# Selection rounds spread over attention heads, with tidying of semaphore names, wait helpers and the pool evacuation path

A Trainium2 kernel in raw Bass, reviewed for correctness before it was run.

## The reference

~~~python
import math
import jax, jax.numpy as jnp
from jax import lax
import numpy as np
D_MODEL = 1024
BATCH = 1
SEQ = 2048
DEPTH = 1
PLE_DIM = 256
HEAD_DIM = 64
ATTN_HEADS = 8
KV_HEADS = 2
ATTN_WIDTH = ATTN_HEADS * HEAD_DIM
IDX_HEADS = 4
IDX_DIM = 64
TOPK_MAX = 256
Q_BLOCK = 128
POOL_WINDOWS = (2, 4, 8, 16)
POOL_GROUPS = len(POOL_WINDOWS)
POOL_WIDTH = D_MODEL - ATTN_WIDTH
POOL_GROUP_DIM = POOL_WIDTH // POOL_GROUPS
MIX_WIDTH = ATTN_WIDTH + POOL_WIDTH
D_FF = 4 * D_MODEL
ROPE_THETA = 500000.0
ROT_DIM = HEAD_DIM // 4
EPS = 1e-6
ATTN_SCALE = HEAD_DIM ** -0.5
IDX_SCALE = IDX_DIM ** -0.5
IN_WIDTHS = (ATTN_HEADS * HEAD_DIM,
             KV_HEADS * HEAD_DIM,
             KV_HEADS * HEAD_DIM,
             IDX_HEADS * IDX_DIM,
             IDX_DIM,
             IDX_HEADS,
             POOL_WIDTH)
IN_WIDTH = sum(IN_WIDTHS)
IN_SPLITS = tuple(int(v) for v in np.cumsum(IN_WIDTHS)[:-1])
kernel_name = "hybrid_dsa_pool_parallel_block"
def rmsnorm(x, g):
    xf = x.astype(jnp.float32)
    y = xf * lax.rsqrt(jnp.mean(xf * xf, axis=-1, keepdims=True) + EPS)
    return (y * g.astype(jnp.float32)).astype(x.dtype)
def rope_tables(positions):
    inv_freq = ROPE_THETA ** (-jnp.arange(0, ROT_DIM, 2, dtype=jnp.float32) / ROT_DIM)
    ang = positions.astype(jnp.float32)[..., None] * inv_freq
    return jnp.cos(ang)[:, :, None, :], jnp.sin(ang)[:, :, None, :]
def rope_partial(x, cos, sin):
    half = ROT_DIM // 2
    x1, x2, rest = x[..., :half], x[..., half:ROT_DIM], x[..., ROT_DIM:]
    c, s = cos.astype(x.dtype), sin.astype(x.dtype)
    return jnp.concatenate([x1 * c - x2 * s, x2 * c + x1 * s, rest], axis=-1)
def dsa_attention(q, k, v, q_idx, k_idx, w_idx):
    B, S, H, Dh = q.shape
    G = k.shape[2]
    R = H // G
    n_keep = min(TOPK_MAX, S // 4)
    nb = S // Q_BLOCK
    key_pos = jnp.arange(S)
    q_pos = key_pos.reshape(nb, Q_BLOCK)
    gather = jax.vmap(lambda table, idx: table[idx])
    def to_blocks(a):
        return a.reshape((B, nb, Q_BLOCK) + a.shape[2:]).swapaxes(0, 1)
    def block(args):
        qb, qib, wb, tq = args
        logits = jnp.einsum('bqhd,bsd->bqhs', qib, k_idx).astype(jnp.float32) * IDX_SCALE
        score = jnp.einsum('bqh,bqhs->bqs', wb.astype(jnp.float32), jax.nn.relu(logits))
        causal = key_pos[None, :] <= tq[:, None]
        score = jnp.where(causal[None], score, -jnp.inf)
        _, sel = lax.top_k(score, n_keep)
        valid = sel <= tq[None, :, None]
        kg = gather(k, sel)
        vg = gather(v, sel)
        qg = qb.reshape(B, Q_BLOCK, G, R, Dh)
        s = jnp.einsum('bqgrd,bqkgd->bqgrk', qg, kg).astype(jnp.float32) * ATTN_SCALE
        s = jnp.where(valid[:, :, None, None, :], s, -jnp.inf)
        pr = jax.nn.softmax(s, axis=-1).astype(vg.dtype)
        o = jnp.einsum('bqgrk,bqkgd->bqgrd', pr, vg)
        return o.reshape(B, Q_BLOCK, H * Dh)
    out = lax.map(block, (to_blocks(q), to_blocks(q_idx), to_blocks(w_idx), q_pos))
    return out.swapaxes(0, 1).reshape(B, S, H * Dh)
def pool_mixer(u, w_grp, scale):
    B, S, C = u.shape
    ug = u.reshape(B, S, POOL_GROUPS, POOL_GROUP_DIM)
    csum = jnp.cumsum(ug.astype(jnp.float32), axis=1)
    t = jnp.arange(S)
    means = []
    for g, w in enumerate(POOL_WINDOWS):
        cg = csum[:, :, g]
        lag = jnp.pad(cg, ((0, 0), (w, 0), (0, 0)))[:, :S]
        cnt = jnp.minimum(t + 1, w).astype(jnp.float32)[None, :, None]
        means.append((cg - lag) / cnt)
    mean = jnp.stack(means, axis=2)
    r = (mean - ug.astype(jnp.float32)).astype(u.dtype)
    y = jnp.einsum('bsgc,gcd->bsgd', r, w_grp)
    return y.reshape(B, S, C) * scale
def setup_inputs(seed: int = 0) -> dict:
    key = jax.random.key(seed)
    ks = jax.random.split(key, 20)
    f32 = jnp.float32
    def nrm(k, shape, fan_in):
        return jax.random.normal(k, shape, f32) * (fan_in ** -0.5)
    def gain(k, n):
        return 1.0 + 0.05 * jax.random.normal(k, (DEPTH, n), f32)
    x = jax.random.normal(ks[0], (BATCH, SEQ, D_MODEL), f32)
    p = jax.random.normal(ks[1], (DEPTH, BATCH, SEQ, PLE_DIM), f32)
    offset = jax.random.randint(ks[2], (BATCH, 1), 0, 4096, dtype=jnp.int32)
    positions = (offset + jnp.arange(SEQ, dtype=jnp.int32)[None, :]).astype(jnp.int32)
    return {
        "x": x,
        "p": p,
        "positions": positions,
        "g_mix_pre": gain(ks[3], D_MODEL),
        "w_in": nrm(ks[4], (DEPTH, D_MODEL, IN_WIDTH), D_MODEL),
        "w_pool": nrm(ks[5], (DEPTH, POOL_GROUPS, POOL_GROUP_DIM, POOL_GROUP_DIM), POOL_GROUP_DIM),
        "pool_scale": 1.0 + 0.1 * jax.random.normal(ks[6], (DEPTH, POOL_WIDTH), f32),
        "w_o": nrm(ks[7], (DEPTH, MIX_WIDTH, D_MODEL), MIX_WIDTH),
        "g_mix_post": gain(ks[8], D_MODEL),
        "g_mlp_pre": gain(ks[9], D_MODEL),
        "w_up": nrm(ks[10], (DEPTH, D_MODEL, D_FF), D_MODEL),
        "w_down": nrm(ks[11], (DEPTH, D_FF, D_MODEL), D_FF),
        "g_mlp_post": gain(ks[12], D_MODEL),
        "w_ple_gate": nrm(ks[13], (DEPTH, D_MODEL, D_MODEL), D_MODEL),
        "w_ple_proj": nrm(ks[14], (DEPTH, PLE_DIM, D_MODEL), PLE_DIM),
        "g_ple_post": gain(ks[15], D_MODEL),
    }
def reference(x, p, positions, g_mix_pre, w_in, w_pool, pool_scale, w_o, g_mix_post,
              g_mlp_pre, w_up, w_down, g_mlp_post, w_ple_gate, w_ple_proj, g_ple_post):
    B, S, _ = x.shape
    cos, sin = rope_tables(positions)
    h = x
    for i in range(DEPTH):
        hn = rmsnorm(h, g_mix_pre[i])
        z = hn @ w_in[i]
        zq, zk, zv, zqi, zki, zw, zp = jnp.split(z, IN_SPLITS, axis=-1)
        q = rope_partial(zq.reshape(B, S, ATTN_HEADS, HEAD_DIM), cos, sin)
        k = rope_partial(zk.reshape(B, S, KV_HEADS, HEAD_DIM), cos, sin)
        v = zv.reshape(B, S, KV_HEADS, HEAD_DIM)
        qi = rope_partial(zqi.reshape(B, S, IDX_HEADS, IDX_DIM), cos, sin)
        ki = rope_partial(zki.reshape(B, S, 1, IDX_DIM), cos, sin)[:, :, 0]
        wi = zw * (IDX_HEADS ** -0.5)
        attn_out = dsa_attention(q, k, v, qi, ki, wi)
        pool_out = pool_mixer(zp, w_pool[i], pool_scale[i])
        mix = jnp.concatenate([attn_out, pool_out], axis=-1) @ w_o[i]
        h = h + rmsnorm(mix, g_mix_post[i])
        hn = rmsnorm(h, g_mlp_pre[i])
        m = jnp.square(jax.nn.relu(hn @ w_up[i])) @ w_down[i]
        h = h + rmsnorm(m, g_mlp_post[i])
        gate = jax.nn.sigmoid(h @ w_ple_gate[i])
        e = p[i] @ w_ple_proj[i]
        h = h + rmsnorm(gate * e, g_ple_post[i])
    return h
_drawn_inputs = setup_inputs
def setup_inputs(seed=0):
    import zlib
    import numpy as np
    out = dict(_drawn_inputs(seed))
    spreads = {}
    factors = {}
    for name, (base, spread) in spreads.items():
        noise = np.random.default_rng([zlib.crc32(name.encode()), seed]).standard_normal(out[name].shape)
        drawn = base * np.exp(spread * noise) if base else spread * noise
        out[name] = __import__('jax').numpy.asarray(drawn.astype(out[name].dtype))
    for name, factor in factors.items():
        out[name] = (out[name] * factor).astype(out[name].dtype)
    return out
~~~

## The kernel before

This version passed the check below.

Parts that the change does not touch are left out, as marked.

~~~python
from contextlib import ExitStack
import numpy as np
import concourse.bass as bass
from concourse import mybir
P = 128
F32 = mybir.dt.float32
F32R = mybir.dt.float32r
I32 = mybir.dt.int32
ALU = mybir.AluOpType
ACT = mybir.ActivationFunctionType
AX_X = mybir.AxisListType.X
HEAD = 64
Q_HEADS = 8
KV_HEADS = 2
IDX_HEADS = 4
KEEP = 256
WINDOWS = (2, 4, 8, 16)
HALO = 16
ROT_HALF = 8
THETA = 500000.0
EPS = 1e-6
MASKED = -1.0e30
LEAST = -3.0e38
ROUND = 12582912.0
TWO_PI = (6.28125, 1.9340515136718750e-3, 2 * np.pi - 6.28125 - 1.9340515136718750e-3)
PI_SAFE = 3.1415925
TILES = 16
STEPS = [(0, 1, P, 2 * P)] + [(i, 2, P * (i + 2), P * (i + 3)) for i in range(1, TILES - 1, 2)] + [(TILES - 1, 1, TILES * P, 0)]
def blocks_of(keys):
    tiles = keys // P
    n = -(-tiles // 4)
    cuts = [tiles * b // n * P for b in range(n + 1)]
    return [(lo, hi - lo) for lo, hi in zip(cuts, cuts[1:])]
ROUNDS = 32
PICK = 1 + 4 * ROUNDS + 8
ROUND_CUTS = (0, 8, 9, 13, 17, 22, 27, 32, 32, 32, 32)
def counted_by_act(keys):
    return -(-keys // P * 9 // 16) * P
class Count:
    def __init__(self, per_group):
        self.per = per_group
        self.before = [sum(per_group[g] * STEPS[g][1] for g in range(n)) for n in range(len(STEPS))]
    def at(self, g, t, k):
        return self.before[g] + t * self.per[g] + k
def hybrid_block(nc, x, p, positions, g_mix_pre, w_in, w_pool, pool_scale, w_o, g_mix_post,
                 g_mlp_pre, w_up, w_down, g_mlp_post, w_ple_gate, w_ple_proj, g_ple_post, out):
    S, D = x.shape[1], x.shape[2]
    T = S // P
    K = D // P
    W_IN = w_in.shape[2]
    FF = w_up.shape[2]
    PLE = p.shape[3]
    KP = PLE // P
    G = len(WINDOWS)
    Z_A, Z_B = 512, 1024
    Z_POOL = W_IN - G * P
    Z_C = Z_POOL - Z_B
    CH = 512
    CT = CH // P
    NCH = S // CH
    FT = FF // P
    QUARTERS = 4
    QF = FT // QUARTERS
    PIECES = 2 * FT
    AHEAD = 3
    ZB = Q_HEADS + IDX_HEADS + 2 * (KV_HEADS + 1)
    NQ = Q_HEADS + IDX_HEADS
    assert (S, D, T, K, FT) == (2048, 1024, 16, 8, 32) and Z_C == HEAD + IDX_HEADS
    h2_dram = nc.dram_tensor("h2_scratch", [S, D], F32, kind="Internal").ap()
    hnT_dram = nc.dram_tensor("hnT_scratch", [P, K, S], F32, kind="Internal").ap()
    q_dram = nc.dram_tensor("q_scratch", [S, NQ * HEAD], F32, kind="Internal").ap()
    pool_dram = nc.dram_tensor("pool_scratch", [P, G, S], F32, kind="Internal").ap()
    with ExitStack() as ctx:
        def alloc(stack):
            return lambda name, shape, dt=F32: stack.enter_context(nc.sbuf_tensor(name, shape, dt))
        def sem(name):
            return ctx.enter_context(nc.semaphore(name))
        bank = ctx.enter_context(nc.psum_tensor("bank", [P, 8, 512], F32))
# ... lines 79 to 214 left out
        pool_st = sem("pool_st")
        mixer_step = sem("mixer_step")
        edge_step = sem("edge_step")
        y_ps = sem("y_ps")
# ... lines 219 to 244 left out
        o_rdy = sem("o_rdy")
        oT_ps = sem("oT_ps")
        mixT_rdy = sem("mixT_rdy")
        wo_ps = sem("wo_ps")
        ssB_rdy = sem("ssB_rdy")
        msB_rdy = sem("msB_rdy")
        rstdB_rdy = sem("rstdB_rdy")
        h2_step = sem("h2_step")
        hn2_rdy = sem("hn2_rdy")
        hn2T_ps = sem("hn2T_ps")
        hn2T_rdy = sem("hn2T_rdy")
        h2_st = sem("h2_st")
        hn2T_st = sem("hn2T_st")
        wc_ld = sem("wc_ld")
        raw_ld = [sem("raw_ld_even"), sem("raw_ld_odd")]
        w_hi_rdy = sem("w_hi_rdy")
        w_lo_rdy = sem("w_lo_rdy")
        piece_used = sem("piece_used")
        hn_hi_rdy = sem("hn_hi_rdy")
        hn_lo_rdy = sem("hn_lo_rdy")
        hn2T_ld = sem("hn2T_ld")
        h2_ld = sem("h2_ld")
        p_ld = sem("p_ld")
        pT2_ps = sem("pT2_ps")
        pT2_ev = sem("pT2_ev")
        relu2_step = sem("relu2_step")
        hid_step = sem("hid_step")
        down_ev = sem("down_ev")
        ssC_rdy = sem("ssC_rdy")
        msC_rdy = sem("msC_rdy")
        rstdC_rdy = sem("rstdC_rdy")
        m_step = sem("m_step")
        h3T_ps = sem("h3T_ps")
        h3T_rdy = sem("h3T_rdy")
        e_ps = sem("e_ps")
        gate_ps = sem("gate_ps")
        sig_rdy = sem("sig_rdy")
        ge_rdy = sem("ge_rdy")
        out_step = sem("out_step")
        out_st = sem("out_st")
        x_tiles = x[0].rearrange("(t p) d -> t p d", p=P)
        out_tiles = out[0].rearrange("(t p) d -> t p d", p=P)
        top_blocks = [len(blocks_of(g[3])) if g[3] > KEEP else 0 for g in STEPS]
        idx_n = Count([IDX_HEADS * n for n in top_blocks])
        score_n = Count([IDX_HEADS * n + 1 if n else 0 for n in top_blocks])
        pick_n = Count([PICK if n else 0 for n in top_blocks])
        raised_n = Count([1 if n else 0 for n in top_blocks])
        round_n = Count([ROUNDS if n else 0 for n in top_blocks])
        head_n = Count([Q_HEADS * len(blocks_of(g[2])) for g in STEPS])
        UP = ((0, 1), (4, 5))
        DOWN = (((4, 5, 6, 7), (0, 1, 2, 3)), ((0, 1, 2, 3), (4, 5, 6, 7)))
        HN = 4
        KS = K // HN
        def split4(ap):
            return ap.rearrange("p (a b) -> p a b", b=P)
        def rounds_of(part):
            return range(ROUND_CUTS[part], ROUND_CUTS[part + 1])
        def piece_width(p):
            return P if p % (2 * QF) < QF else 512
# ... lines 304 to 315 left out
        def _(sp):
# ... lines 317 to 324 left out
            def load_x(i, u):
                sp.dma_start(x_in[:, u, :], x_tiles[i]).then_inc(x_ld[u], 16)
            def hold():
                sp.nop(nofuse=True)
            load_x(0, 0)
            load_x(1, 1)
            for k in range(K):
                sp.dma_start(w_in_raw[:, k, :], w_in[0, k * P:(k + 1) * P, :]).then_inc(w_in_ld[k // (K // 2)], 16)
            def projection_traffic(i, u, last):
                sp.wait_ge(xn_rdy, i + 1)
                hold()
                if not last:
                    load_x(i + 2, u)
                sp.wait_ge(rot_step, 6 * i + 6)
                hold()
                sp.dma_start(q_dram[bass.ts(i, P), :], zs[:, u, 0:NQ, :].rearrange("p a d -> p (a d)")).then_inc(q_st[u], 16)
                sp.wait_ge(y_ev, i + 1)
                hold()
                sp.dma_start(pool_dram[:, :, bass.ts(i, P)], y_pool[:]).then_inc(pool_st, 16)
            projection_traffic(0, 0, False)
# ... lines 345 to 351 left out
            sp.wait_ge(k_lo_ev, T)
            sp.wait_ge(mixer_step, 10 * T)
            sp.wait_ge(q_st[0], 8 * T)
            sp.wait_ge(q_st[1], 8 * T)
            sp.wait_ge(pool_st, 16 * T)
            def tail_traffic(i, first):
                if not first:
                    sp.wait_ge(wo_ps, i)
                    hold()
                sp.dma_start(mixT_t[:, 4:8, :], pool_dram[:, :, bass.ts(i, P)]).then_inc(tail_ld, 16)
                if not first:
                    sp.wait_ge(h2_step, 3 * i)
                    hold()
                sp.dma_start(x_t[:], x_tiles[i]).then_inc(tail_ld, 16)
                sp.wait_ge(h2_step, 3 * i + 3)
                hold()
                sp.dma_start(h2_dram[bass.ts(i, P), :], h2_t[:]).then_inc(h2_st, 16)
                sp.wait_ge(hn2T_rdy, 2 * i + 2)
                hold()
                sp.dma_start(hnT_dram[:, :, bass.ts(i, P)], hn2T_t[:]).then_inc(hn2T_st, 16)
            def step_traffic(i, g, first, first_tail=False):
                if not first:
                    sp.wait_ge(qT_ps, i)
                    hold()
                for e in range(2):
                    heads = q_dram[bass.ts(i, P), 0:Q_HEADS * HEAD].rearrange("p (a d) -> p a d", d=HEAD)
                    sp.dma_start(q_t[:, 0:Q_HEADS, e, :], heads).then_inc(q_ld, 16)
                if top_blocks[g]:
                    for e in range(2):
                        heads = q_dram[bass.ds(P * i + P, P), Q_HEADS * HEAD:].rearrange("p (a d) -> p a d", d=HEAD)
                        sp.dma_start(q_t[:, Q_HEADS:, e, :], heads).then_inc(qi_ld, 16)
                if not first:
                    tail_traffic(i - 1, first_tail)
            step_traffic(0, 0, True)
            for k in range(K):
                sp.dma_start(wo_sb[:, k, :], w_o[0, k * P:(k + 1) * P, :]).then_inc(wo_ld, 16)
            row_over_partitions(g_post_row[:], g_mix_post).then_inc(wo_ld, 16)
            for g in range(1, len(STEPS) - 1):
                i0, n = STEPS[g][:2]
                if g == 1:
                    step_traffic(1, 1, False, True)
                    step_traffic(2, 1, False)
                else:
                    with sp.Fori(0, n) as t:
                        step_traffic(i0 + t, g, False)
            step_traffic(T - 1, len(STEPS) - 1, False)
            tail_traffic(T - 1, False)
            sp.wait_ge(h2_st, 16 * T)
            sp.nop(nofuse=True)
            sp.wait_ge(hn2T_st, 16 * T)
            sp.nop(nofuse=True)
            def chunk_traffic(c, first):
                if not first:
                    sp.wait_ge(piece_used, PIECES * c - QF)
                    sp.nop(nofuse=True)
                    sp.wait_ge(pT2_ps, 2 * c)
                    sp.nop(nofuse=True)
                sp.dma_start(p_in[:], p[0, 0, bass.ts(c, CH), :].rearrange("(a q) d -> q a d", q=P)).then_inc(p_ld, 16)
                sp.dma_start(hn_lo[:].bitcast(F32), hnT_dram[:, :, bass.ts(c, CH)]).then_inc(hn2T_ld, 16)
                for s in range(PIECES // 2):
                    if s >= 2 or not first:
                        sp.wait_ge(w_lo_rdy, PIECES * c + 2 * (s - 2) + 2)
                        hold()
                    q, s_in = s // QF, s % QF
                    if s_in < QF // 2:
                        f = QF * q + 2 * s_in
                        src = w_up[0, :, P * f:P * (f + 2)].rearrange("(k q) f -> q k f", q=P)
                        dst = w_raw[:, s % 2, :].rearrange("p (k f) -> p k f", f=2 * P)
                    else:
                        half, f = (s_in - 4) // 2, QF * q + 4 * (s_in % 2)
                        src = w_down[0, P * f:P * (f + 4), 512 * half:512 * (half + 1)].rearrange("(a q) d -> q a d", q=P)
                        dst = w_raw[:, s % 2, :].rearrange("p (a d) -> p a d", d=512)
                    sp.dma_start(dst, src).then_inc(raw_ld[s % 2], 16)
                    if first and s == 1:
                        for k in range(K):
                            sp.dma_start(w_gate_sb[:, k, :], w_ple_gate[0, k * P:(k + 1) * P, :]).then_inc(wc_ld, 16)
                        for k in range(KP):
                            sp.dma_start(w_ple_sb[:, k, :], w_ple_proj[0, k * P:(k + 1) * P, :]).then_inc(wc_ld, 16)
                        row_over_partitions(g_mlp_row[:], g_mlp_post).then_inc(wc_ld, 16)
                        row_over_partitions(g_ple_row[:], g_ple_post).then_inc(wc_ld, 16)
                    if s == QF:
                        if not first:
                            sp.wait_ge(out_step, 2 * CT * c)
                            hold()
                        sp.dma_start(h2[:], h2_dram[bass.ts(c, CH), :].rearrange("(a q) d -> q a d", q=P)).then_inc(h2_ld, 16)
            chunk_traffic(0, True)
            with sp.Fori(1, NCH) as c:
                chunk_traffic(c, False)
            sp.wait_ge(out_st, 16 * T)
            sp.nop(nofuse=True)
        @block.gpsimd
        def _(pool):
            pool.memset(ident[:], 0.0).then_inc(setup_step, 1)
            pool.memset(causal[:], 0.0).then_inc(setup_step, 1)
            pool.memset(zp[:, :, 0:HALO], 0.0).then_inc(setup_step, 1)
            pool.memset(minus_half[:], -0.5).then_inc(setup_step, 1)
            for n in range(ROT_HALF):
                f = np.float32(THETA) ** np.float32(-2.0 * n / (2 * ROT_HALF))
                pool.memset(freq[:, n:n + 1], float(f)).then_inc(setup_step, 1)
            for g, w in enumerate(WINDOWS):
                pool.memset(edge[:, g, :], 1.0).then_inc(setup_step, 1)
            pool.wait_ge(setup_step, 4 + ROT_HALF + G)
            for g, w in enumerate(WINDOWS):
                for t in range(w - 1):
                    pool.memset(edge[:, g, t:t + 1], float(w) / (t + 1)).then_inc(const_rdy, 1)
            pool.affine_select(out=ident[:], in_=ident[:], compare_op=ALU.not_equal, fill=1.0, base=0,
                               pattern=[[-1, P]], channel_multiplier=1).then_inc(const_rdy, 1)
# ... lines 459 to 464 left out
            MIXER_STEPS = 10
            def mixer(i, first):
                pool.wait_ge(zp_ev, i + 1)
                if not first:
                    pool.wait_ge(y_ps, i)
                W = HALO + P
                done = [0]
                def link(ins):
                    done[0] += 1
                    ins.then_inc(mixer_step, 1)
                    pool.wait_ge(mixer_step, i * MIXER_STEPS + done[0])
                sums = [sum_a, sum_b, sum_a, sum_b]
                src = zp
# ... lines 478 to 487 left out
                for g, w in enumerate(WINDOWS):
                    pool.nop(nofuse=True)
                    link(nc.gpsimd.tensor_scalar(r_pool[:, g, :], sums[g][:, g, HALO:W], 1.0 / w, None, ALU.mult))
                link(nc.gpsimd.tensor_tensor(r_pool[:], r_pool[:], zp[:, :, HALO:W], ALU.subtract))
                pool.nop(nofuse=True)
                link(nc.gpsimd.tensor_copy(zp[:, :, 0:HALO], zp[:, :, P:P + HALO]))
            inv_root(0, 0)
# ... lines 495 to 532 left out
        def _(act):
            act.wait_ge(turns_rdy, 1)
            nc.scalar.activation(trig[:], turns[:], ACT.Sin).then_inc(trig_rdy, 1)
            def evacuate_z(i, u, stored):
                zb = zs[:, u, :, :]
                if stored is not None:
                    act.wait_ge(q_st[u], stored)
                act.wait_ge(za_ps, i + 1)
                nc.scalar.activation(zb[:, 0:8, :], bank[:, 2, :].rearrange("p (a d) -> p a d", d=HEAD),
                                     ACT.Copy, scale=HEAD ** -0.5).then_inc(za_ev, 1)
                act.wait_ge(zb_ps, i + 1)
                nc.scalar.copy(zb[:, 12:16, :].rearrange("p (a e) d -> p a e d", e=2), twice(bank[:, 3, 0:128])).then_inc(zb_ev, 1)
                nc.scalar.copy(values[:, i, :], bank[:, 3, 128:256]).then_inc(zb_ev, 1)
                nc.scalar.copy(zb[:, 8:12, :], bank[:, 3, 256:512].rearrange("p (a d) -> p a d", d=HEAD)).then_inc(zb_ev, 1)
                act.wait_ge(zc_ps, i + 1)
                nc.scalar.copy(zb[:, 16:18, :].rearrange("p (a e) d -> p a e d", e=2), twice(bank[:, 4, 0:HEAD])).then_inc(zc_ev, 1)
                nc.scalar.activation(w_idx[:, i, :], bank[:, 4, HEAD:Z_C], ACT.Copy,
                                     scale=HEAD ** -0.5 * IDX_HEADS ** -0.5).then_inc(zc_ev, 1)
            def evacuate_pool(i, first):
                act.wait_ge(zpT_ps, i + 1)
                if not first:
                    act.wait_ge(mixer_step, 10 * i)
                nc.scalar.copy(zp[:, :, HALO:], split4(bank[:, 7, :])).then_inc(zp_ev, 1)
            def evacuate_hnT(i):
                act.wait_ge(xT_ps, i + 1)
                for n in range(2):
                    nc.scalar.copy(hnT_hi[:, 4 * n:4 * n + 4, :], split4(bank[:, n, :])).then_inc(hnT_hi_rdy, 1)
            def evacuate_k(i):
                act.wait_ge(kT_ps, i + 1)
                nc.scalar.copy(k_hi[:, :, bass.ts(i, P)], split4(bank[:, 6, 0:3 * P])).then_inc(k_hi_ev, 1)
            act.wait_ge(setup_step, 4 + ROT_HALF + G)
            act.wait_ge(small_ld, 16 * 5)
            def step(i, u, x_round, stored, first=False, last=False):
                evacuate_hnT(i)
                if not first:
                    evacuate_k(i - 1)
                    evacuate_pool(i - 1, isinstance(i, int) and i == 1)
                if not last:
                    act.wait_ge(x_ld[1 - u], x_round)
                    nc.scalar.activation(xn[:], x_in[:, 1 - u, :], ACT.Square, scale=float(D) ** -0.5,
                                         accum_out=ss[:, 1 - u:2 - u]).then_inc(ss_rdy, 1)
                evacuate_z(i, u, stored)
                act.wait_ge(zp_ps, i + 1)
                nc.scalar.copy(zp_rows[:], bank[:, 5, :]).then_inc(zp_rows_ev, 1)
            act.wait_ge(x_ld[0], 16)
            nc.scalar.activation(xn[:], x_in[:, 0, :], ACT.Square, scale=float(D) ** -0.5,
                                 accum_out=ss[:, 0:1]).then_inc(ss_rdy, 1)
            for k in range(K):
                act.wait_ge(w_in_ld[k // (K // 2)], 16 * K // 2)
                nc.scalar.activation(w_in_hi[:, k, :], w_in_raw[:, k, :], ACT.Identity,
                                     scale=g_pre_col[:, k:k + 1]).then_inc(w_in_hi_rdy, 1)
            step(0, 0, 16, None, first=True)
            step(1, 1, 32, None)
            with act.Fori(0, (T - 4) // 2) as ii:
                step(2 * ii + 2, 0, 16 * ii + 32, 16 * ii + 16)
                step(2 * ii + 3, 1, 16 * ii + 48, 16 * ii + 16)
            step(T - 2, 0, 8 * T, 8 * T - 16)
            step(T - 1, 1, None, 8 * T - 16, last=True)
            evacuate_k(T - 1)
            evacuate_pool(T - 1, False)
            def split_queries(i, indexer):
                if indexer:
                    act.wait_ge(qiT_ps, i)
                    nc.scalar.copy(q_parts[:, Q_HEADS:, :], split4(bank[:, 2, :])).then_inc(qi_hi, 1)
                act.wait_ge(qT_ps, i + 1)
                for n in range(2):
                    nc.scalar.copy(q_parts[:, 4 * n:4 * n + 4, :], split4(bank[:, 5 + n, :])).then_inc(q_hi, 1)
            def idx_relu(g, t):
                n = 0
                for h in range(IDX_HEADS):
                    for o, w in blocks_of(STEPS[g][3]):
                        act.wait_ge(idx_ps, idx_n.at(g, t, n + 1))
                        if n >= 2:
                            act.wait_ge(score_step, score_n.at(g, t, n - 1))
                        nc.scalar.activation(relu[:, n % 2, 0:w], bank[:, n % 2, 0:w], ACT.Relu).then_inc(relu_rdy, 1)
                        n += 1
            def count_below(g, t, rounds):
                if not top_blocks[g]:
                    return
                n = counted_by_act(STEPS[g][3])
# ... lines 613 to 635 left out
            def attend(g, t, i):
                blks = blocks_of(STEPS[g][2])
                nb = len(blks)
                for h in range(Q_HEADS):
                    rounds = rounds_of(2 + h)
                    for b, (o, w) in enumerate(blks):
# ... lines 642 to 645 left out
                        nc.scalar.copy(probsT[:, m % 2, 0:w], bank[:, 5 + m % 2, 0:w]).then_inc(pT_ev, 1)
                        if b == min(1, nb - 1) and h + 1 < Q_HEADS:
                            exp(g, i, h + 1)
                        if b >= 1 or nb == 1:
                            parts, part = max(nb - 1, 1), max(b - 1, 0)
                            count_below(g, t, rounds[len(rounds) * part // parts:len(rounds) * (part + 1) // parts])
                    if h == 0 and g > 0:
                        tail_norm(i - 1)
            def attn_step(g, t, i):
# ... lines 655 to 664 left out
                attend(g, t, i)
            for g, (i0, n, _, _) in enumerate(STEPS):
                if g < 2 or n == 1:
                    for t in range(n):
                        attn_step(g, t, i0 + t)
                else:
                    with act.Fori(0, n) as t:
                        attn_step(g, t, i0 + t)
            evacuate_oT(T - 1)
            tail_sums(T - 1)
            tail_norm(T - 1)
            def mlp_chunk(c, first, last=False):
                def split(p):
                    if p >= PIECES and last:
                        return
                    act.wait_ge(raw_ld[p // 2 % 2], 16 * (PIECES // 4 * c + p // 4 + 1))
                    if p >= 4 or not first:
                        act.wait_ge(piece_used, PIECES * c + p - 3)
                    nc.scalar.copy(w_hi[:, p % 4, :].rearrange("p (k f) -> p k f", f=piece_width(p)), raw_piece(p)).then_inc(w_hi_rdy, 1)
                def split_input(c):
                    act.wait_ge(hn2T_ld, 16 * c + 16)
                    for n in range(HN):
                        ks = slice(KS * n, KS * (n + 1))
                        nc.scalar.copy(hn_hi[:, ks, :], hn_lo[:, ks, :].bitcast(F32)).then_inc(hn_hi_rdy, 1)
                if first:
                    split(0)
                    split_input(c)
                    for p in range(1, AHEAD):
                        split(p)
                for n in range(2):
                    act.wait_ge(pT2_ps, 2 * c + n + 1)
                    nc.scalar.copy(pT[:, n, :], bank[:, (3, 7)[n], :]).then_inc(pT2_ev, 1)
                for q in range(QUARTERS):
                    for f in range(QF):
                        split(2 * QF * q + f + AHEAD)
                        F = QF * q + f
                        act.wait_ge(piece_used, PIECES * c + 2 * QF * q + f + 1)
                        if F >= 2 or not first:
                            act.wait_ge(hid_step, 2 * (FT * c + F - 1))
                        nc.scalar.activation(square[:, f % 2, :], bank[:, UP[q % 2][f % 2], :], ACT.Relu).then_inc(relu2_step, 1)
                        act.wait_ge(relu2_step, 2 * (FT * c + F) + 1)
                        nc.scalar.activation(square[:, f % 2, :], square[:, f % 2, :], ACT.Square).then_inc(relu2_step, 1)
                    for d in range(QF):
                        split(2 * QF * q + QF + d + AHEAD)
                if not last:
                    split_input(c + 1)
                for a in range(CT):
                    act.wait_ge(down_ev, 2 * CT * QUARTERS * (c + 1) - CT + a + 1)
                    if a > 0:
                        act.wait_ge(ssC_rdy, 3 * CT * c + a)
                    nc.scalar.activation(junk[:], y[:, a, :], ACT.Square, scale=float(D) ** -0.5,
                                         accum_out=ssC[:, a:a + 1]).then_inc(ssC_rdy, 1)
                for a in range(CT):
                    i = CT * c + a
# ... lines 719 to 734 left out
        def _(dve):
# ... lines 736 to 789 left out
            def step(i, u, first, last):
                evacuate_hnT(i)
                if not first:
                    evacuate_k(i - 1)
                if not last:
                    norm(i + 1, 1 - u)
                if not first:
                    evacuate_y(i - 1)
                rope(i, u)
# ... lines 799 to 833 left out
            def search(g, t, rounds):
                if not top_blocks[g]:
                    return
                keys = STEPS[g][3]
# ... lines 838 to 917 left out
            def mask_head(g, t, i, h):
# ... lines 919 to 921 left out
                for b, (o, w) in enumerate(blks):
                    m = h * nb + b
                    dve.wait_ge(s_ps, head_n.at(g, t, m + 1))
                    dve.nop(nofuse=True)
                    nc.vector.tensor_tensor_reduce(out=probs[:, h % 3, o:o + w], in0=bank[:, 2 + m % 3, 0:w],
                                                   in1=mask[:, o:o + w], scale=1.0, scalar=LEAST, op0=ALU.add,
# ... lines 928 to 947 left out
            def attn_step(g, t, i):
# ... lines 949 to 960 left out
                for h in range(Q_HEADS):
                    if h + 2 < Q_HEADS:
                        mask_head(g, t, i, h + 2)
                    if picking and h == Q_HEADS - 2:
                        settle(g, t)
                        select(g, t)
                    if h == 2 and g > 0:
                        evacuate_hn2T(i - 1)
                    search(g, t, rounds_of(2 + h))
                    if h == 0 and g > 0:
                        normalise(i - 1)
                if picking:
# ... lines 973 to 975 left out
                outputs(g, t, i)
            dve.wait_ge(mixer_step, 10 * T)
            dve.wait_ge(const_rdy, sum(WINDOWS) - G + 2)
            dve.wait_ge(q_st[0], 8 * T)
# ... lines 980 to 985 left out
            for g, (i0, n, _, _) in enumerate(STEPS):
# ... lines 987 to 989 left out
                        dve.wait_ge(mask_rdy, min(i0 + t + 3, T + 1))
                else:
                    with dve.Fori(0, n) as t:
                        attn_step(g, t, i0 + t)
                        dve.wait_ge(mask_rdy, i0 + t + 3)
                        dve.nop(nofuse=True)
            residual(T - 1)
            normalise(T - 1)
            evacuate_hn2T(T - 1)
            def mlp_chunk(c, first, last=False):
                def split(p):
                    if p >= PIECES and last:
                        return
                    dve.wait_ge(w_hi_rdy, PIECES * c + p + 1)
                    out_p, hi_p = (w[:, p % 4, :].rearrange("p (k f) -> p k f", f=piece_width(p)) for w in (w_lo, w_hi))
                    nc.vector.tensor_tensor(out_p, raw_piece(p), hi_p.bitcast(F32), ALU.subtract).then_inc(w_lo_rdy, 1)
                def evacuate_down(q, half):
                    dve.wait_ge(piece_used, PIECES * c + 2 * QF * q + QF + QF // 2 * (half + 1))
                    before = 2 * CT * (QUARTERS * c + q) + CT * half
                    if q > 0:
                        dve.wait_ge(down_ev, before - CT)
                    for a in range(CT):
                        dst, src = y[:, a, 512 * half:512 * (half + 1)], bank[:, DOWN[q % 2][half][a], :]
                        if q == 0:
                            nc.vector.tensor_copy(dst, src).then_inc(down_ev, 1)
                        else:
                            nc.vector.tensor_tensor(dst, dst, src, ALU.add).then_inc(down_ev, 1)
                def split_input(c, steps):
                    for n in steps:
                        ks = slice(KS * n, KS * (n + 1))
                        dve.wait_ge(hn_hi_rdy, HN * c + n + 1)
                        nc.vector.tensor_tensor(hn_lo[:, ks, :], hn_lo[:, ks, :].bitcast(F32), hn_hi[:, ks, :].bitcast(F32),
                                                ALU.subtract).then_inc(hn_lo_rdy, 1)
                if first:
                    split(0)
# ... lines 1025 to 1029 left out
                for q in range(QUARTERS):
                    for f in range(QF):
                        split(2 * QF * q + f + AHEAD)
                        if q > 0 and f == 0:
                            evacuate_down(q - 1, 1)
                        F = QF * q + f
# ... lines 1036 to 1066 left out
                for a in range(CT):
# ... lines 1068 to 1070 left out
                    if a + 2 < CT:
                        add_mlp(a + 2)
                    if not last:
                        split_input(c + 1, [a])
                    dve.wait_ge(e_ps, i + 1)
# ... lines 1076 to 1093 left out
        def _(pe):
# ... lines 1095 to 1102 left out
            def transpose_x(i, first):
                pe.wait_ge(xn_rdy, i + 1)
                if not first:
                    pe.wait_ge(y_ev, i - 1)
                transposes((0, 1), xn, xT_ps)
# ... lines 1108 to 1114 left out
            def pool_product(i):
                pe.wait_ge(mixer_step, 10 * i + 9)
                for g in range(G):
                    last = nc.tensor.matmul(bank[:, 0, g * P:(g + 1) * P], w_pool_sb[:, g, :], r_pool[:, g, :],
                                            start=True, stop=True)
                last.then_inc(y_ps, 1)
            def split_product(dst, lhs, rhs, first, last):
                for n, (a, b) in enumerate(((0, 0), (0, 1), (1, 0))):
                    ins = nc.tensor.matmul(dst, lhs[a], rhs[b], start=(first and n == 0), stop=(last and n == 2))
                return ins
            def project_to(b, lo, hi, done_sem, first=False):
# ... lines 1126 to 1131 left out
            def project(i, first):
                for b, (lo, hi), ev, per, ps in ((2, (0, Z_A), za_ev, 1, za_ps), (3, (Z_A, Z_B), zb_ev, 3, zb_ps),
                                                 (4, (Z_B, Z_POOL), zc_ev, 2, zc_ps)):
                    pe.wait_ge(ev, per * i)
                    project_to(b, lo, hi, ps, first and b == 2)
            def transpose_pool(i):
                pe.wait_ge(zp_rows_ev, i + 1)
                transposes((7,), zp_rows, zpT_ps)
            def step(i, u, first):
                transpose_x(i, first)
                if not first:
                    transpose_k(i - 1, 1 - u)
                    transpose_pool(i - 1)
                pe.wait_ge(hnT_lo_rdy, 2 * i + 2)
                project(i, first)
                if not first:
                    pool_product(i - 1)
                project_to(5, Z_POOL, W_IN, zp_ps)
# ... lines 1150 to 1156 left out
            pool_product(T - 1)
            for s, n in ((za_ev, 1), (zb_ev, 3), (zc_ev, 2), (zp_ev, 1), (k_hi_ev, 1), (k_lo_ev, 1), (y_ev, 1), (mixer_step, 10)):
                pe.wait_ge(s, n * T)
            def turn_queries(i, indexer):
# ... lines 1161 to 1201 left out
            def scores(g, t, h, early=None):
# ... lines 1203 to 1205 left out
                for b, (o, w) in enumerate(blks):
                    if early is not None and early != (b < 3):
                        continue
                    m = h * len(blks) + b
# ... lines 1210 to 1212 left out
            def attend(g, t, i):
# ... lines 1214 to 1227 left out
                for h in range(Q_HEADS):
# ... lines 1229 to 1243 left out
                    weigh(h, nb - 1)
                    if h == 1 and g > 0:
                        transpose_hn2(i - 1)
            def attn_step(g, t, i):
# ... lines 1248 to 1266 left out
            def mlp_chunk(c, first):
# ... lines 1268 to 1272 left out
                    last.then_inc(pT2_ps, 1)
                pe.wait_ge(h3T_rdy, 2 * CT * c)
                pe.wait_ge(ge_rdy, 2 * CT * c)
                pe.wait_ge(sig_rdy, 2 * CT * c)
                for q in range(QUARTERS):
                    for f in range(QF):
                        p = 2 * QF * q + f
                        pe.wait_ge(w_lo_rdy, PIECES * c + p + 1)
                        if f >= 2:
                            pe.wait_ge(relu2_step, 2 * (FT * c + QF * q + f - 2) + 1)
                        elif q > 0:
                            pe.wait_ge(down_ev, 2 * CT * (QUARTERS * c + q) - CT)
                        for k in range(K):
                            if p == 0 and k % KS == 0:
                                pe.wait_ge(hn_lo_rdy, HN * c + k // KS + 1)
                            w = [part[:, p % 4, k * P:(k + 1) * P] for part in (w_hi, w_lo)]
                            last = split_product(bank[:, UP[q % 2][f % 2], :], w, (hn_hi[:, k, :], hn_lo[:, k, :]), k == 0, k == K - 1)
                        last.then_inc(piece_used, 1)
                    if q > 0:
                        pe.wait_ge(down_ev, 2 * CT * (QUARTERS * c + q))
                    else:
                        pe.wait_ge(pT2_ev, 2 * c + 2)
                    for d in range(QF):
                        p, half = 2 * QF * q + QF + d, d // (QF // 2)
                        pe.wait_ge(w_lo_rdy, PIECES * c + p + 1)
                        for r in range(2):
                            f = 2 * (d % (QF // 2)) + r
                            if half == 0:
                                pe.wait_ge(hid_step, 2 * (FT * c + QF * q + f) + 2)
                            w = [part[:, p % 4, r * 512:(r + 1) * 512] for part in (w_hi, w_lo)]
                            for a in range(CT):
                                hid_a = [part[:, f, a * P:(a + 1) * P] for part in (hid_hi, hid_lo)]
                                last = split_product(bank[:, DOWN[q % 2][half][a], :], hid_a, w, f == 0, f == QF - 1)
                        last.then_inc(piece_used, 1)
                def transpose_h3(a):
                    i = CT * c + a
                    pe.wait_ge(m_step, 2 * i + 2)
                    pe.wait_ge(h3T_rdy, 2 * i)
                    transposes((0, 5), h2[:, a, :], h3T_ps)
                def embed(a):
                    pe.wait_ge(ge_rdy, 2 * (CT * c + a))
                    for n in range(2):
                        for k in range(KP):
                            last = nc.tensor.matmul(bank[:, (1, 6)[n], :], pT[:, k, a * P:(a + 1) * P],
                                                    w_ple_sb[:, k, n * 512:(n + 1) * 512], start=(k == 0), stop=(k == KP - 1))
                    last.then_inc(e_ps, 1)
                if first:
                    pe.wait_ge(wc_ld, 16 * (K + KP + 2))
                pe.wait_ge(down_ev, 2 * CT * QUARTERS * (c + 1))
                embed(0)
                transpose_h3(0)
# ... lines 1324 to 1339 left out
_INS = ["x", "p", "positions", "g_mix_pre", "w_in", "w_pool", "pool_scale", "w_o", "g_mix_post",
        "g_mlp_pre", "w_up", "w_down", "g_mlp_post", "w_ple_gate", "w_ple_proj", "g_ple_post"]
def kernel(**inputs):
# ... lines 1343 to 1346 left out
    for name in _INS:
        a = np.ascontiguousarray(inputs[name])
        arrays[f"in_{name}"] = a
        args.append(nc.dram_tensor(f"in_{name}", a.shape, mybir.dt.from_np(a.dtype), kind="ExternalInput").ap())
    shape = arrays["in_x"].shape
    args.append(nc.dram_tensor("out_h", shape, F32, kind="ExternalOutput").ap())
# ... lines 1353 to 1356 left out
~~~

## The change

The change spreads the 32 threshold-search rounds for the next tile's key selection more evenly over the current tile's attention heads: four rounds on each of heads 0 to 4 and three on head 5, where heads 2 to 4 used to carry five each. It also renames the MLP piece semaphore to `piece_done` and uses the existing `hold()` helper wherever the sync queue issued a bare non-fused nop. `evacuate_pool` loses its first-tile special case, because a wait for zero is satisfied at once. The unused `out_tiles` view is dropped.

~~~diff
--- before.py
+++ after.py
@@ -32,9 +32,9 @@
     cuts = [tiles * b // n * P for b in range(n + 1)]
     return [(lo, hi - lo) for lo, hi in zip(cuts, cuts[1:])]
 ROUNDS = 32
 PICK = 1 + 4 * ROUNDS + 8
-ROUND_CUTS = (0, 8, 9, 13, 17, 22, 27, 32, 32, 32, 32)
+ROUND_CUTS = (0, 8, 9, 13, 17, 21, 25, 29, 32, 32, 32)
 def counted_by_act(keys):
     return -(-keys // P * 9 // 16) * P
 class Count:
     def __init__(self, per_group):
@@ -258,9 +258,9 @@
         wc_ld = sem("wc_ld")
         raw_ld = [sem("raw_ld_even"), sem("raw_ld_odd")]
         w_hi_rdy = sem("w_hi_rdy")
         w_lo_rdy = sem("w_lo_rdy")
-        piece_used = sem("piece_used")
+        piece_done = sem("piece_done")
         hn_hi_rdy = sem("hn_hi_rdy")
         hn_lo_rdy = sem("hn_lo_rdy")
         hn2T_ld = sem("hn2T_ld")
         h2_ld = sem("h2_ld")
@@ -282,9 +282,8 @@
         ge_rdy = sem("ge_rdy")
         out_step = sem("out_step")
         out_st = sem("out_st")
         x_tiles = x[0].rearrange("(t p) d -> t p d", p=P)
-        out_tiles = out[0].rearrange("(t p) d -> t p d", p=P)
         top_blocks = [len(blocks_of(g[3])) if g[3] > KEEP else 0 for g in STEPS]
         idx_n = Count([IDX_HEADS * n for n in top_blocks])
         score_n = Count([IDX_HEADS * n + 1 if n else 0 for n in top_blocks])
         pick_n = Count([PICK if n else 0 for n in top_blocks])
@@ -396,17 +395,17 @@
                         step_traffic(i0 + t, g, False)
             step_traffic(T - 1, len(STEPS) - 1, False)
             tail_traffic(T - 1, False)
             sp.wait_ge(h2_st, 16 * T)
-            sp.nop(nofuse=True)
+            hold()
             sp.wait_ge(hn2T_st, 16 * T)
-            sp.nop(nofuse=True)
+            hold()
             def chunk_traffic(c, first):
                 if not first:
-                    sp.wait_ge(piece_used, PIECES * c - QF)
-                    sp.nop(nofuse=True)
+                    sp.wait_ge(piece_done, PIECES * c - QF)
+                    hold()
                     sp.wait_ge(pT2_ps, 2 * c)
-                    sp.nop(nofuse=True)
+                    hold()
                 sp.dma_start(p_in[:], p[0, 0, bass.ts(c, CH), :].rearrange("(a q) d -> q a d", q=P)).then_inc(p_ld, 16)
                 sp.dma_start(hn_lo[:].bitcast(F32), hnT_dram[:, :, bass.ts(c, CH)]).then_inc(hn2T_ld, 16)
                 for s in range(PIECES // 2):
                     if s >= 2 or not first:
@@ -437,9 +436,9 @@
             chunk_traffic(0, True)
             with sp.Fori(1, NCH) as c:
                 chunk_traffic(c, False)
             sp.wait_ge(out_st, 16 * T)
-            sp.nop(nofuse=True)
+            hold()
         @block.gpsimd
         def _(pool):
             pool.memset(ident[:], 0.0).then_inc(setup_step, 1)
             pool.memset(causal[:], 0.0).then_inc(setup_step, 1)
@@ -547,12 +546,11 @@
                 act.wait_ge(zc_ps, i + 1)
                 nc.scalar.copy(zb[:, 16:18, :].rearrange("p (a e) d -> p a e d", e=2), twice(bank[:, 4, 0:HEAD])).then_inc(zc_ev, 1)
                 nc.scalar.activation(w_idx[:, i, :], bank[:, 4, HEAD:Z_C], ACT.Copy,
                                      scale=HEAD ** -0.5 * IDX_HEADS ** -0.5).then_inc(zc_ev, 1)
-            def evacuate_pool(i, first):
+            def evacuate_pool(i):
                 act.wait_ge(zpT_ps, i + 1)
-                if not first:
-                    act.wait_ge(mixer_step, 10 * i)
+                act.wait_ge(mixer_step, 10 * i)
                 nc.scalar.copy(zp[:, :, HALO:], split4(bank[:, 7, :])).then_inc(zp_ev, 1)
             def evacuate_hnT(i):
                 act.wait_ge(xT_ps, i + 1)
                 for n in range(2):
@@ -565,9 +563,9 @@
             def step(i, u, x_round, stored, first=False, last=False):
                 evacuate_hnT(i)
                 if not first:
                     evacuate_k(i - 1)
-                    evacuate_pool(i - 1, isinstance(i, int) and i == 1)
+                    evacuate_pool(i - 1)
                 if not last:
                     act.wait_ge(x_ld[1 - u], x_round)
                     nc.scalar.activation(xn[:], x_in[:, 1 - u, :], ACT.Square, scale=float(D) ** -0.5,
                                          accum_out=ss[:, 1 - u:2 - u]).then_inc(ss_rdy, 1)
@@ -588,9 +586,9 @@
                 step(2 * ii + 3, 1, 16 * ii + 48, 16 * ii + 16)
             step(T - 2, 0, 8 * T, 8 * T - 16)
             step(T - 1, 1, None, 8 * T - 16, last=True)
             evacuate_k(T - 1)
-            evacuate_pool(T - 1, False)
+            evacuate_pool(T - 1)
             def split_queries(i, indexer):
                 if indexer:
                     act.wait_ge(qiT_ps, i)
                     nc.scalar.copy(q_parts[:, Q_HEADS:, :], split4(bank[:, 2, :])).then_inc(qi_hi, 1)
@@ -678,9 +676,9 @@
                     if p >= PIECES and last:
                         return
                     act.wait_ge(raw_ld[p // 2 % 2], 16 * (PIECES // 4 * c + p // 4 + 1))
                     if p >= 4 or not first:
-                        act.wait_ge(piece_used, PIECES * c + p - 3)
+                        act.wait_ge(piece_done, PIECES * c + p - 3)
                     nc.scalar.copy(w_hi[:, p % 4, :].rearrange("p (k f) -> p k f", f=piece_width(p)), raw_piece(p)).then_inc(w_hi_rdy, 1)
                 def split_input(c):
                     act.wait_ge(hn2T_ld, 16 * c + 16)
                     for n in range(HN):
@@ -697,9 +695,9 @@
                 for q in range(QUARTERS):
                     for f in range(QF):
                         split(2 * QF * q + f + AHEAD)
                         F = QF * q + f
-                        act.wait_ge(piece_used, PIECES * c + 2 * QF * q + f + 1)
+                        act.wait_ge(piece_done, PIECES * c + 2 * QF * q + f + 1)
                         if F >= 2 or not first:
                             act.wait_ge(hid_step, 2 * (FT * c + F - 1))
                         nc.scalar.activation(square[:, f % 2, :], bank[:, UP[q % 2][f % 2], :], ACT.Relu).then_inc(relu2_step, 1)
                         act.wait_ge(relu2_step, 2 * (FT * c + F) + 1)
@@ -1003,9 +1001,9 @@
                     dve.wait_ge(w_hi_rdy, PIECES * c + p + 1)
                     out_p, hi_p = (w[:, p % 4, :].rearrange("p (k f) -> p k f", f=piece_width(p)) for w in (w_lo, w_hi))
                     nc.vector.tensor_tensor(out_p, raw_piece(p), hi_p.bitcast(F32), ALU.subtract).then_inc(w_lo_rdy, 1)
                 def evacuate_down(q, half):
-                    dve.wait_ge(piece_used, PIECES * c + 2 * QF * q + QF + QF // 2 * (half + 1))
+                    dve.wait_ge(piece_done, PIECES * c + 2 * QF * q + QF + QF // 2 * (half + 1))
                     before = 2 * CT * (QUARTERS * c + q) + CT * half
                     if q > 0:
                         dve.wait_ge(down_ev, before - CT)
                     for a in range(CT):
@@ -1286,9 +1284,9 @@
                             if p == 0 and k % KS == 0:
                                 pe.wait_ge(hn_lo_rdy, HN * c + k // KS + 1)
                             w = [part[:, p % 4, k * P:(k + 1) * P] for part in (w_hi, w_lo)]
                             last = split_product(bank[:, UP[q % 2][f % 2], :], w, (hn_hi[:, k, :], hn_lo[:, k, :]), k == 0, k == K - 1)
-                        last.then_inc(piece_used, 1)
+                        last.then_inc(piece_done, 1)
                     if q > 0:
                         pe.wait_ge(down_ev, 2 * CT * (QUARTERS * c + q))
                     else:
                         pe.wait_ge(pT2_ev, 2 * c + 2)
@@ -1302,9 +1300,9 @@
                             w = [part[:, p % 4, r * 512:(r + 1) * 512] for part in (w_hi, w_lo)]
                             for a in range(CT):
                                 hid_a = [part[:, f, a * P:(a + 1) * P] for part in (hid_hi, hid_lo)]
                                 last = split_product(bank[:, DOWN[q % 2][half][a], :], hid_a, w, f == 0, f == QF - 1)
-                        last.then_inc(piece_used, 1)
+                        last.then_inc(piece_done, 1)
                 def transpose_h3(a):
                     i = CT * c + a
                     pe.wait_ge(m_step, 2 * i + 2)
                     pe.wait_ge(h3T_rdy, 2 * i)
~~~

## The check

The check is the build for the chip, then a run in the instruction-level simulator with its race detector on. The run must end, and the outputs must be finite and agree with the reference within bounds. The ways it can end:

A. it passes
B. a data race: two accesses to the same memory (SBUF, PSUM or DRAM) that nothing orders, a PSUM bank conflict among them
C. a semaphore race: a wait that different increments can meet, or an increment or clear that is not ordered with a wait and can change what the wait sees
D. deadlock or hang: instructions wait on each other for ever, whether the build finds the cycle, the simulator stops, or the run times out
E. NaN or inf turns up in an output or on the way
F. wrong values: finite, but they differ from the reference by more than the check allows
G. a read of memory that was never written or still holds another tile's data, or an access out of bounds
H. the build refuses the kernel: no space, an operand or instruction that the hardware rules do not allow, or a check of the builder such as low-precision accumulation
I. the chip stops the program with an error

## The review, before the run

**Round schedule.** This is the only edit that moves work.
- `rounds_of(part)` runs from `ROUND_CUTS[part]` to `ROUND_CUTS[part+1]`. Both engines call `rounds_of(2 + h)` in the head loop.
- The old ranges for h=0..7 were 9-13, 13-17, 17-22, 22-27, 27-32, then empty.
- The new ranges are 9-13, 13-17, 17-21, 21-25, 25-29, 29-32, then empty.
- Cuts 0 to 4 are unchanged, so `rounds_of(0)` and `rounds_of(1)` are too. The tuple still has 11 entries and reaches 32 without a gap. `PICK` and `ROUNDS` per step are unchanged.

**Finish before use.** VectorE calls `settle` and `select` when `h == Q_HEADS - 2`, which is h=6. The last search now follows `mask_head(7)` at h=5, so all 32 rounds precede `settle`. `select` still follows the last mask read by `mask_head`. A range reaching into h=6 would have broken this, because `search` comes after `settle` in that iteration; the range there is empty.

**ScalarE's share.** `count_below` is sliced by `len(rounds) * part // parts`.
- With nb=4 there are 3 parts: four rounds split 1, 1, 2 and three split 1, 1, 1.
- With nb=3 there are 2 parts: four split 2, 2 and three split 1, 2.
- With nb=1 or 2 there is one part.

Every round is issued once, in order. No part that had a round becomes empty, so no ordering edge between the two engines disappears at heads 2 to 4.

**Deadlock at h=5.** This was the main doubt, since h=5 had no rounds before.
- VectorE does `mask_head(7)` and then the search. ScalarE does copies, `exp(6)`, then counts.
- `exp(6)` needs `mask_head(6)`, issued at h=4.
- `h + 2 < Q_HEADS` still holds at h=5, so this has the shape of h=4, which carried five rounds and passed. The visible extras sit at h=0, 1, 2 and 6.
- ScalarE finishes its h=5 counts before its h=6 copies, which TensorE needs to go on. What TensorE does with those copies therefore stays behind the counts.

**`evacuate_pool`.** The call for tile 0 now executes `act.wait_ge(mixer_step, 0)`, which is met at once. The passing kernel already has zero waits: `pe.wait_ge(h3T_rdy, 2 * CT * c)` with c=0 and `pe.wait_ge(ev, per * i)` with i=0. For later tiles the wait is still `10 * i`, including the Fori expression. Both callers drop the second argument.

**`piece_done`.** The definition, two TensorE increments and every shown wait are renamed: the sync queue, ScalarE `split`, the ScalarE relu wait, and `evacuate_down`. Counts are unchanged at `2 * QF` per quarter, so `PIECES` = 64 per chunk. A leftover use could only be in omitted lines. The likely one is VectorE's write of the hidden activations over the previous quarter. That is already protected by `evacuate_down(q - 1, 1)` at f=0, which waits for every down piece of that quarter.

**`hold()`.** It is defined in the same sync function as `sp.nop(nofuse=True)`, before every new use, so the instructions are identical.

**`out_tiles`.** This deserves the least trust. The definition is removed and the output stores are in omitted code. The stores number T (`out_st` reaches `16 * T`), so a per-tile view would have been natural there. A surviving use would be a NameError at build. No shown line uses it, and the store can slice `out` directly, as `h2_dram[bass.ts(i, P), :]` does for its scratch tensor.

**Numerics, shapes, memory.** The same 32 rounds run on the same data in the same order. No tile, dtype or bank changes, so no new uninitialised read or rounding difference arises.

Chances: A 93%, B 1.5%, C 0.5%, D 1.5%, E 0.2%, F 0.8%, G 0.3%, H 2%, I 0.2%.

Forecast: A

## The result

The version passed the check.

## Why

The change has one scheduling edit, one guard removed, one semaphore rename, one helper substitution and one dead view deleted. Each keeps an ordering that the passing version already had.

**Search rounds.** Both engines take the same slices: VectorE from `search(g, t, rounds_of(2 + h))`, ScalarE from `rounds = rounds_of(2 + h)`. With the new tuple, h=0 to h=5 get 9-13, 13-17, 17-21, 21-25, 25-29 and 29-32. Cuts 0 to 4 are unchanged, so the rounds before the head loop are too. All 32 rounds occur once and in order, which keeps `PICK = 1 + 4 * ROUNDS + 8` and `ROUNDS` true for `pick_n` and `round_n`.

**The new place, h=5.** VectorE runs `settle` and `select` under `if picking and h == Q_HEADS - 2`, that is at h=6, and in each trip `search` comes after that test. The rounds at h=5 are therefore the last that may run before `settle`, and `rounds_of(8)`, the h=6 range, is 32 to 32, empty. A cut of 31 at index 8 would have put round 31 after `settle`. A tuple that never reached 32 would have left counts short of the fixed `ROUNDS` per tile. Either slip should break the selection; which symptom comes first depends on omitted bodies.

**ScalarE inside a head.** The slice `len(rounds) * part // parts` covers each range whole. Four rounds over three parts give 1, 1, 2, and three give 1, 1, 1. Over two parts they give 2, 2 and 1, 2. A head with fewer rounds cannot lose one.

**No new cycle at h=5.** `mask_head(g, t, i, h + 2)` still runs there, for head 7, before the search, and `exp(g, i, h + 1)` needs head 6, masked one trip earlier. The trip has the form of h=4, which ran five rounds before the change. The run ended, so no wait cycle stopped it.

**`evacuate_pool`.** The guard skipped the wait only for tile 0. Without it, tile 0 waits for `mixer_step` to reach 0, which already holds. Every later tile keeps `act.wait_ge(mixer_step, 10 * i)`, so `zp` is overwritten only after the previous tile's ten mixer steps. Dropping the wait along with the guard could have let ScalarE overwrite `zp` under the mixer's tenth step, the halo copy, which no other shown wait covers.

**Names.** `last.then_inc(piece_done, 1)` stands in both halves of a quarter, 16 per quarter and 64 per chunk, as before. A waiter left on `piece_used`, or a store left on `out_tiles`, would be an undefined name when the block functions are traced. The build succeeded, so neither remains in the traced code.

**`hold()`.** It is `sp.nop(nofuse=True)` under a name defined in the same function, so the instructions are identical.

The evidence does not settle whether the flatter schedule is faster, or how much slack h=5 has: the bodies of `search`, `count_below` and `settle` are left out and no timing is shown.

## On a chip

A chip run is not shown. The change adds no PSUM access, DMA or new operand layout, so by the code shown it brings no new kind of hazard, but it moves search rounds in time against TensorE and ScalarE work, and whether that saves anything on the chip is open. The Trainium skill (page "PSUM — Partial Sum Buffer") says that overlapping accesses by two engines to one bank and quadrant raise an error rather than stall, so a clean run there needs the same semaphores to keep such accesses apart at the chip's real speeds.

## The review in hindsight

The forecast was right. The deciding step was to expand both versions of `ROUND_CUTS` into a range per head and set the last non-empty one, 29-32 at h=5, against `settle` at h=6, noting that `search` comes after it in the same trip. That turned a vague worry about moved work into one comparison.

Computing the `len(rounds) * part // parts` slices with numbers also closed the possibility of a lost round.

The argument against a deadlock at h=5 was weaker. It leaned on likeness to h=4 and on the extras visible at h=0, 1, 2 and 6, since the search bodies are omitted. The review called this its main doubt, and the run ended as the argument said it would.

The removed `out_tiles` was named as the least trusted place. That was reasonable with the stores out of view, and the successful build answers it.

## What to carry to other kernels

When a table spreads a fixed amount of work over loop trips, expand it into a range per trip. Check that the ranges cover everything once, that every engine slices the same table, and that the last non-empty trip comes before the consumer, including the order of statements inside that trip. When a first-trip guard around a wait is removed, evaluate the wait at trip zero: a wait for at least zero is already met. Then check that the later trips keep their targets. For a rename or a deleted view, look for every use; a successful build shows that the traced code reached no undefined name.
